# A change to a kernel

A Trainium2 kernel in raw Bass. Each change is traced through the code before it is run; then its result is given, and at the end why.

## The inputs

From the reference program:

~~~python
D_MODEL = 1024
BATCH = 1
SEQ = 1024
DEPTH = 1
SSM_GROUP = 16
SSM_STATE = 64
SSM_WIDTH = D_MODEL // 2
SSM_GROUPS = SSM_WIDTH // SSM_GROUP
HEAD_DIM = 64
ATTN_PATTERNS = ((128, 1), (512, 4), (2048, 16))
N_PATTERNS = len(ATTN_PATTERNS)
HEADS_PER_PATTERN = (D_MODEL // 2) // HEAD_DIM
N_ATTN_HEADS = N_PATTERNS * HEADS_PER_PATTERN
ATTN_WIDTH = N_ATTN_HEADS * HEAD_DIM
ATTN_OUT = HEADS_PER_PATTERN * HEAD_DIM
BLOCK = 128
N_IN = SSM_WIDTH + 3 * ATTN_WIDTH + 2 * D_MODEL
D_FF = 2816
CONV_WIDTH = 3
EPS = 1e-6
kernel_name = "hybrid_s5_dilated_attn_convffn"
_drawn_inputs = setup_inputs
def setup_inputs(seed: int = 0) -> dict:
    key = jax.random.key(seed)
    ks = jax.random.split(key, 24)
    f32 = jnp.float32
    def nrm(k, shape, scale):
        return jax.random.normal(k, shape, f32) * scale
    gp = (DEPTH, SSM_GROUPS, SSM_STATE)
    return {
        'x': nrm(ks[0], (BATCH, SEQ, D_MODEL), 1.0),
        'norm_mix_g': 1.0 + nrm(ks[1], (DEPTH, D_MODEL), 0.02),
        'w_in': nrm(ks[2], (DEPTH, D_MODEL, N_IN), D_MODEL ** -0.5),
        'ssm_lambda_re': -0.5 * jnp.exp(nrm(ks[3], gp, 0.05)),
        'ssm_lambda_im': jnp.broadcast_to(jnp.pi * jnp.arange(SSM_STATE, dtype=f32), gp) + nrm(ks[4], gp, 0.01),
        'ssm_log_dt': jax.random.uniform(ks[5], (DEPTH, SSM_GROUPS), f32, math.log(1e-3), math.log(1e-1)),
        'ssm_b_re': nrm(ks[6], (DEPTH, SSM_GROUPS, SSM_STATE, SSM_GROUP), (2 * SSM_GROUP) ** -0.5),
        'ssm_b_im': nrm(ks[7], (DEPTH, SSM_GROUPS, SSM_STATE, SSM_GROUP), (2 * SSM_GROUP) ** -0.5),
        'ssm_c_re': nrm(ks[8], (DEPTH, SSM_GROUPS, SSM_GROUP, SSM_STATE), SSM_STATE ** -0.5),
        'ssm_c_im': nrm(ks[9], (DEPTH, SSM_GROUPS, SSM_GROUP, SSM_STATE), SSM_STATE ** -0.5),
        'ssm_d': nrm(ks[10], (DEPTH, SSM_WIDTH), 1.0),
        'glu_w_val': nrm(ks[11], (DEPTH, SSM_WIDTH, D_MODEL), SSM_WIDTH ** -0.5),
        'glu_w_gate': nrm(ks[12], (DEPTH, SSM_WIDTH, D_MODEL), SSM_WIDTH ** -0.5),
        'q_norm_g': 1.0 + nrm(ks[13], (DEPTH, HEAD_DIM), 0.02),
        'k_norm_g': 1.0 + nrm(ks[14], (DEPTH, HEAD_DIM), 0.02),
        'w_attn_up': nrm(ks[15], (DEPTH, ATTN_OUT, D_MODEL), ATTN_OUT ** -0.5),
        'w_out': nrm(ks[16], (DEPTH, D_MODEL, D_MODEL), D_MODEL ** -0.5),
        'norm_ffn_g': 1.0 + nrm(ks[17], (DEPTH, D_MODEL), 0.02),
        'ffn_w_gate': nrm(ks[18], (DEPTH, D_MODEL, D_FF), D_MODEL ** -0.5),
        'ffn_w_up': nrm(ks[19], (DEPTH, D_MODEL, D_FF), D_MODEL ** -0.5),
        'ffn_conv_w': nrm(ks[20], (DEPTH, CONV_WIDTH, D_FF), CONV_WIDTH ** -0.5),
        'ffn_conv_b': nrm(ks[21], (DEPTH, D_FF), 0.01),
        'ffn_w_down': nrm(ks[22], (DEPTH, D_FF, D_MODEL), D_FF ** -0.5),
    }
def setup_inputs(seed=0):
    import zlib
    import numpy as np
    out = dict(_drawn_inputs(seed))
    spreads = {}
    factors = {'norm_mix_g': 6.747,
     'ssm_lambda_re': 8.0,
     'ssm_lambda_im': 2.804,
     'ssm_log_dt': 2.904,
     'ssm_b_re': 3.929,
     'ssm_b_im': 3.977,
     'ssm_c_re': 3.93,
     'ssm_c_im': 4.009,
     'q_norm_g': 8.0,
     'k_norm_g': 8.0,
     'norm_ffn_g': 3.701,
     'ffn_conv_b': 8.0}
    for name, (base, spread) in spreads.items():
        noise = np.random.default_rng([zlib.crc32(name.encode()), seed]).standard_normal(out[name].shape)
        drawn = base * np.exp(spread * noise) if base else spread * noise
        out[name] = __import__('jax').numpy.asarray(drawn.astype(out[name].dtype))
    for name, factor in factors.items():
        out[name] = (out[name] * factor).astype(out[name].dtype)
    return out
~~~

## The kernel

This version passes the check below. Parts that the changes do not touch are left out, as marked.

~~~python
from contextlib import ExitStack
import numpy as np
import concourse.bass as bass
from concourse import mybir
F32 = mybir.dt.float32
F32R = mybir.dt.float32r
ALU = mybir.AluOpType
ACT = mybir.ActivationFunctionType
P = 128
T = 1024
D = 1024
KC = D // P
HT = 512
DH = 64
HEADS = 8
HP = HEADS // 2
DIL = (1, 4, 16)
NPAT = len(DIL)
# ... lines 19 to 50 left out
        self.eng, self.sem, self.base, self.n = eng, sem, 0, 0
# ... lines 52 to 61 left out
def bass_hybrid_block(nc, xT, wblocks, wup, masks, consts, gmix, gffn, gqk, lam, bmat, cmat, dsk, cw, smallc, out):
    ctx = ExitStack()
    with ctx:
        def sem(name):
            return ctx.enter_context(nc.semaphore(name))
# ... lines 67 to 75 left out
        sb = tensors(ctx)
        cst_s = sb("cst_s", [P, 3, P])
        ident, blk_ones, ones = cst_s[:, 0], cst_s[:, 1], cst_s[:, 2]
# ... lines 79 to 91 left out
        sb = tensors(ctx)
# ... lines 93 to 99 left out
        sb = tensors(ctx)
# ... lines 101 to 111 left out
            mag8 = sb("mag8", [P, NGROUP])
        sb = tensors(ctx)
        rs1 = sb("rs1", [P, T])
        sb("over_tables", [P, 672])
        h_stack = ExitStack()
        sb = tensors(h_stack)
        hhi = sb("hhi", [P, KC, T], F32R)
        hlo = sb("hlo", [P, KC, T], F32R)
        with ExitStack() as s:
            sb = tensors(s)
            qkv_t = [[sb(f"{x}{g}", [P, T]) for x in ("qn", "kn", "vv")] for g in range(2)]
            sp = sb("sp", [P, 4, 2, 256])
            ptr = sb("ptr", [P, 2, HT])
            vt = sb("vt", [P, T])
            qkv_t.append([sb(f"{x}2", [P, T]) for x in ("qn", "kn", "vv")])
            qn, kn = ([t[i] for t in qkv_t] for i in range(2))
            vv = [t[2][:].rearrange("p (c d) -> p c d", d=P) for t in qkv_t]
            run_n = sb("run_n", [P, T])
            run_z = sb("run_z", [P, T])
            num = sb("num", [P, T])
            ab_h0 = sb("ab_h0", [P, 2, HT])
            t_num = sb("t_num", [P, 2, HT])
            t_z = sb("t_z", [P, HT])
        with ExitStack() as s:
            sb = tensors(s)
            x0 = sb("x0", [P, KC, T])
        with ExitStack() as s:
# ... lines 139 to 144 stand in the diff
            negm = sb("negm", [P, 8, 2])
            den = sb("den", [P, 8, 2])
            utmp = sb("utmp", [P, CH, NCH])
            rtmp = sb("rtmp", [P, 2, GB, NCH // 2])
            hx = sb("hx", [P, T])
            with ExitStack() as s_prep:
                sb = tensors(s_prep)
                lam_s = sb("lam_s", [P, 3, NGROUP])
                pr = sb("pr", [P, 12, NGROUP])
                er = sb("er", [P, 9, NGROUP])
                ei = sb("ei", [P, 9, NGROUP])
                mg = sb("mg", [P, 9, NGROUP])
            with ExitStack() as s_ab:
                ab_h1 = tensors(s_ab)("ab_h1", [P, 2, HT])
            ab = (ab_h0, ab_h1)
        with ExitStack() as s:
            sb = tensors(s)
            tb = sb("tb", [P, GB, CH, GC])
            gp = sb("gp", [P, GB, CH, GC])
            gg = sb("gg", [P, GB, CH + 1, GC])
            ttmp = sb("ttmp", [P, GB, CH + 1, GC])
            b_in = sb("b_in", [P, 2, GB, GC])
            c_in = sb("c_in", [P, 2, GB, GC])
            uu = sb("uu", [P, GB, NCH])
            sb("pad_uu", [P, 2 * P])
            ohi = sb("ohi", [P, HP, T], F32R)
            olo = sb("olo", [P, HP, T], F32R)
# ... lines 172 to 219 left out
        h_stack.close()
        with ExitStack() as s:
            sb = tensors(s)
            thi = sb("thi", [P, 4, KC // 2, HT], F32R)
            tlo = sb("tlo", [P, 4, KC // 2, HT], F32R)
        with ExitStack() as s:
            sb = tensors(s)
            sb("over_t2", [P, 2 * T])
            dhi0 = sb("dhi0", [P, T], F32R)
            dlo0 = sb("dlo0", [P, T], F32R)
            x1r = sb("x1r", [P, KC, T])
            osb = sb("osb", [P, KC // 2, T])
            fhi = sb("fhi", [P, 2, T], F32R)
            flo = sb("flo", [P, 2, T], F32R)
            ff = sb("ff", [P, NF, T])
        dhi, dlo = (dhi0, whi[1]), (dlo0, wlo[1])
        stat = [hx[:], rtmp[:].rearrange("p a g k -> p (a g k)")]
        bank = [ctx.enter_context(nc.psum_tensor(f"bank{i}", [P, HT], F32)) for i in range(8)]
        b_proj, b_nb, b_s, b_t, b_o = bank[0:2], bank[2], bank[3:5], bank[5], bank[6:8]
        loaded = [sem(f"loaded{i}") for i in range(2)]
        hi_done, lo_done = sem("hi_done"), sem("lo_done")
        groups = sem("groups")
        gm_in, gq_in, gqk_done, xadd_done, gpre = (sem(x) for x in ("gm_in", "gq_in", "gqk_done", "xadd_done", "gpre"))
        const_in, cst_in, small_in, lam_in, x_in = sem("const_in"), sem("cst_in"), sem("small_in"), sem("lam_in"), [sem(f"x_in{i}") for i in range(KC)]
        dve_c, act_c, pool_c, waits = sem("dve_c"), sem("act_c"), sem("pool_c"), sem("waits")
        xsq_done, rs_done, ssx_done = sem("xsq_done"), sem("rs_done"), sem("ssx_done")
# ... lines 246 to 251 stand in the diff
        mask_in = [sem(f"mask_in{g}") for g in range(NPAT)]
        mt_done, dt_done, m_read, d_read, ab_exp, merged, stat_done = (
            sem(x) for x in ("mt_done", "dt_done", "m_read", "d_read", "ab_exp", "merged", "stat_done"))
        z_sum, rz_done, ab_in = sem("z_sum"), sem("rz_done"), sem("ab_in")
        o_ready, pool_dma, u_out = sem("o_ready"), sem("pool_dma"), sem("u_out")
        o_in, osplit = [sem(f"o_in{i}") for i in range(HP - 1)], sem("osplit")
        sg_done, zb_done = sem("sg_done"), sem("zb_done")
        zb_out = [sem(f"zb_out{i}") for i in range(2)]
        bc_in, tb_done, gt_done, gp_done = sem("bc_in"), sem("tb_done"), sem("gt_done"), sem("gp_done")
        tr_done, w1_done, kt_done, m_in = (sem(x) for x in ("tr_done", "w1_done", "kt_done", "m_in"))
        u_in, rt_in, v_done, state_done, y_done, y_ev, y_out = (
            sem(x) for x in ("u_in", "rt_in", "v_done", "state_done", "y_done", "y_ev", "y_out"))
        mm_zero = sem("mm_zero")
        y_in, ydu, yg_done, ysplit_hi, ysplit = [sem(f"y_in{i}") for i in range(HP)], sem("ydu"), sem("yg_done"), sem("ysplit_hi"), sem("ysplit")
        sga_done, sgt_done, zb_in, z_done = (sem(x) for x in ("sga_done", "sgt_done", "zb_in", "z_done"))
        zs_hi, zs_lo = sem("zs_hi"), sem("zs_lo")
        t2_done, kt_ev, ln_done = sem("t2_done"), sem("kt_ev"), sem("ln_done")
        xr_in = [sem(f"xr_in{i}") for i in range(2)]
        x1_done, x1_out = sem("x1_done"), sem("x1_out")
        hx_done, hhi_done, h_lo = sem("hx_done"), sem("hhi_done"), sem("h_lo")
        cv_done, gelu_done, ff_done = (sem(x) for x in ("cv_done", "gelu_done", "ff_done"))
        gs_done, tap_done = sem("gs_done"), sem("tap_done")
        tsc_done, tadd_done, thi_done, tlo_done = (sem(x) for x in ("tsc_done", "tadd_done", "thi_done", "tlo_done"))
        t_in = [sem(f"t_in{i}") for i in range(2)]
        pair_in = [sem(f"pair_in{i}") for i in range(2)]
        hi_p, lo_p, prod = sem("hi_p"), sem("lo_p"), sem("prod")
# ... lines 278 to 299 left out
        def by_residue(ap, g, h):
            dil = DIL[g]
            n = T // dil
            return ap.rearrange("p (r i) -> p i r", r=dil)[:, h * n // 2:(h + 1) * n // 2, :]
        def natural(ap, g, h):
            dil = DIL[g]
            v = ap.rearrange("p (i r) -> p r i", r=dil)
            return half(ap, h).rearrange("p (r i) -> p r i", r=1) if dil == 1 else v[:, h * dil // 2:(h + 1) * dil // 2, :]
        def split2(ap, g):
            dil = DIL[g]
# ... lines 310 to 506 left out
        def _(pool):
            chain = Chain(pool, pool_c)
            def lo(n, par, cols=1024):
                pool.wait_ge(hi_done, n + 1)
                pool.tensor_tensor(wlo[par][:, 0:cols], raw[par][:, 0:cols], whi[par][:, 0:cols].bitcast(F32),
                                   ALU.subtract).then_inc(lo_done, 1)
            link, tt = chain.link, pool.tensor_tensor
            def cmul(dr, di, ar, ai, br, bi, tmp):
                link(tt(dr, ar, br, ALU.mult))
                link(tt(tmp, ai, bi, ALU.mult))
                link(tt(dr, dr, tmp, ALU.subtract))
# ... lines 518 to 537 left out
            def ssm_ratio():
# ... lines 539 to 547 left out
                link(tt(pr[:, 11], pr[:, 11], pr[:, 9], ALU.subtract))
# ... lines 549 to 594 left out
            def qk_scale(n, g, b, gi):
                pool.wait_ge(rn_done, 4 * n + gi + 1)
                pool.wait_ge(pev, 2 * (b + gi // 2) + gi % 2 + 1)
                dst = by_residue((qn if gi < 2 else kn)[g][:, :], g, gi % 2)
                src = rn[:, gi % 2, :].rearrange("p (i r) -> p i r", r=DIL[g])
# ... lines 600 to 625 left out
            def weigh(a, ag, hp, h):
                nm = natural(num[:, :], ag, h)
                pool.wait_ge(d_read, 2 * a + h + 2)
                pool.tensor_tensor(nm, nm, split2(t_num[:, h, :], ag), ALU.add).then_inc(merged, 1)
            def normalise(ag, hp, h):
                nm = natural(num[:, :], ag, h)
                pool.wait_ge(merged, hpc(hp, ag) + h + 3)
# ... lines 633 to 672 left out
            pool.sem_inc(merged, 2)
# ... lines 674 to 727 left out
            def rest(i, u, u_par):
                pool.wait_ge(hi_p, SLOTS * u + i)
                pool.tensor_tensor(piece[i][1], weights(u_par)[i], piece[i][0].bitcast(F32), ALU.subtract).then_inc(lo_p, 1)
            for i in range(1, SLOTS + 1):
                rest(i, 0, 0)
            for i in range(1, SLOTS + 1):
                rest(i, 1, 1)
            with pool.Fori(1, NU // 2) as i2:
                for p in range(2):
                    for i in range(1, SLOTS + 1):
                        rest(i, 2 * i2 + p, p)
            def lo_down(n, par):
                pool.wait_ge(hi_done, n + 1)
                pool.tensor_tensor(dlo[par][:], raw[par][:], dhi[par][:].bitcast(F32), ALU.subtract).then_inc(lo_done, 1)
            with pool.Fori(0, 11) as j:
                lo_down(B_D + 2 * j, 0)
                lo_down(B_D + 2 * j + 1, 1)
        @block.tensor
        def _(pe):
            def mm3(ps, par, w0, k_list, hi, lo_, h, start, stop):
                for k in k_list:
                    c = w0(k)
                    a, b, x, y = whi[par][:, c:c + P], wlo[par][:, c:c + P], half(hi[:, k, :], h), half(lo_[:, k, :], h)
                    nc.tensor.matmul(ps, a, x, start=start and k == k_list[0], stop=False)
                    nc.tensor.matmul(ps, a, y, start=False, stop=False)
                    last = nc.tensor.matmul(ps, b, x, start=False, stop=stop and k == k_list[-1])
                return last
            def cols(k):
                return k * P
# ... lines 757 to 764 stand in the diff
                    nc.tensor.matmul(b_o[1][:, 0:2 * P], ident, cst_s[:, 1:3], start=True, stop=True)
                for k in range(KC + LAG):
                    if k < KC:
                        if k == 0:
                            ready(0)
                        pe.wait_ge(h_lo, k + 1)
                        for h in range(2):
                            last = mm3(b_proj[h][:], 0, cols, [k], hhi, hlo, h, k == 0, k == KC - 1)
                            if k == KC - 1:
                                last.then_inc(groups, 1)
                    c = k - LAG
                    if c == 0:
                        ready(1)
                    if c >= 0:
                        for h in range(2):
                            last = mm3(b_s[h][:], 1, cols, [c], hhi, hlo, h, c == 0, c == KC - 1)
                            if c == KC - 1:
                                last.then_inc(groups, 1)
                    if k == KC - 1:
                        pe.wait_ge(xadd_done, KC - 1)
                        for h, bk in enumerate((b_t, b_nb)):
                            nc.tensor.matmul(bk[:], ones, half(utmp[:].rearrange("p j k -> p (j k)"), h),
                                             start=True, stop=True).then_inc(ssx_done, 1)
                ready(2)
                for i in range(4):
                    h, part = i // 2, i % 2
# ... lines 791 to 793 left out
                    if i:
                        pe.wait_ge(ln_done, i)
                    sum_squares(0, i)
# ... lines 797 to 808 left out
                if part == 1:
                    last.then_inc(groups, 1)
            def slot(n, g, b, a, ag, hp):
                par0 = {0: 0, 1: 1, 2: 0}.get(g)
                for j in range(12):
                    if n is None and j < 4:
                        quarter(B_U3, 1, j)
                    if n is None and j in GB0_STEPS:
                        quarter(B_E1, 0, GB0_STEPS.index(j))
                    if n is not None:
                        blk, h, part = j // 4, j // 2 % 2, j % 2
                        if part == 0:
                            if h == 0:
                                ready(b + blk)
                            pe.wait_ge(pev, 2 * (b + blk) + h - 1)
                        last = mm3(b_proj[h][:], (par0 + blk) % 2, cols, range(4 * part, 4 * part + 4), hhi, hlo, h,
                                   part == 0, part == 1)
                        if part == 1:
                            last.then_inc(groups, 1)
                    if a is not None:
                        if j in (0, 1):
                            if j == 0:
                                pe.wait_ge(m_read, 2 * a + 1)
                                pe.wait_ge(ln_done, 4 * a + 4)
                                pe.wait_ge(pev, vgroups(ag, hp))
                            else:
                                pe.wait_ge(vev_done, 2 * a + 1)
# ... lines 836 to 848 stand in the diff
                        if h:
                            pe.wait_ge(m_read, 2 * a + 2)
                        elif n is not None:
                            pe.wait_ge(ln_done, 4 * n + 4)
                        for s_ in range(4):
                            last = nc.tensor.transpose(b_nb[:, s_ * P:(s_ + 1) * P], stat[h][:, s_ * P:(s_ + 1) * P], ident)
                        last.then_inc(mt_done, 1)
                    if a is not None and j in (10, 11):
                        h = j - 10
                        if h:
                            pe.wait_ge(d_read, 2 * a + 2)
                        else:
                            pe.wait_ge(tev, 8 * a + 8)
                        for s_ in range(4):
                            last = nc.tensor.transpose(b_t[:, s_ * P:(s_ + 1) * P], stat[h][:, HT + s_ * P:HT + (s_ + 1) * P], ident)
                        last.then_inc(dt_done, 1)
                    if a is not None:
                        if j in (0, 2, 4, 6):
                            if j == 0:
                                pe.wait_ge(nrm_done, 4 * a + 4)
                            else:
                                pe.wait_ge(smx_done, 4 * a + j // 2)
                            for s_ in (j, j + 1):
                                s0 = keys(ag, s_)
                                for x in range(2):
                                    r = slice(DH * x, DH * (x + 1))
                                    last = nc.tensor.matmul(b_s[x][:, 256 * (s_ % 2) + s0:256 * (s_ % 2) + 256],
                                                            qn[ag][r, s_ * P:(s_ + 1) * P],
                                                            kn[ag][r, (s_ - 1) * P + s0:(s_ + 1) * P], start=True, stop=True)
                            last.then_inc(s_done, 1)
                        if j in (4, 6, 8, 10):
                            for s_ in (j - 4, j - 3):
                                if s_ == 0:
                                    pe.wait_ge(vev_done, 2 * a + 2)
                                pe.wait_ge(tev, 8 * a + s_ + 1)
                                k0 = keys(ag, s_) // P
                                for x in range(2):
                                    r = slice(DH * x, DH * (x + 1))
                                    for kb in range(k0, 2):
                                        c = (2 * x + kb) * P
                                        last = nc.tensor.matmul(b_o[s_ // 4][r, (s_ % 4) * P:(s_ % 4 + 1) * P], vv[ag][:, s_ - 1 + kb, r],
                                                                ptr[:, s_ % 2, c:c + P], start=kb == k0, stop=kb == 1)
                                last.then_inc(pv_done, 1)
                        if 2 <= j < 10:
                            s_ = j - 2
                            pe.wait_ge(exp_done, 8 * a + s_ + 1)
                            if s_ == 0:
                                pe.wait_ge(d_read, 2 * a + 1)
                            else:
                                pe.wait_ge(tev, 8 * a + s_)
                            for x in range(2):
                                for kb in range(keys(ag, s_) // P, 2):
# ... lines 901 to 906 stand in the diff
            def tables(it, first=False):
                pe.wait_ge(tb_done, it + 1)
                if not first:
                    pe.wait_ge(y_ev, 2 * it)
                for sub in range(2):
                    for q4 in range(4):
                        gl = 4 * sub + q4
                        last = nc.tensor.transpose(bank[4 + sub][:, q4 * P:(q4 + 1) * P], tb[:, gl].rearrange("p n c -> p (n c)"), ident)
                    last.then_inc(tr_done, 1)
            def taps(it):
                pe.wait_ge(gt_done, it + 1)
                for sub in range(2):
                    for q4 in range(4):
                        gl = 4 * sub + q4
                        last = nc.tensor.matmul(bank[6 + sub][0:GC, q4 * P:(q4 + 1) * P], tb[:, gl, 0, :],
                                                gg[:, gl, 0:CH].rearrange("p n c -> p (n c)"), start=True, stop=True)
                last.then_inc(kt_done, 1)
            def chunk_inputs(it):
                pe.wait_ge(w1_done, 2 * it + 2)
                pe.wait_ge(kt_ev, it + 1)
                pe.wait_ge(u_in, 16 * CH * (it + 1))
                for sub in range(2):
                    for q4 in range(4):
                        gl = 4 * sub + q4
                        nc.tensor.matmul(bank[4 + 2 * sub][:, q4 * P:(q4 + 1) * P], w1[:, gl], uu[:, gl], start=True, stop=True)
                        last = nc.tensor.matmul(bank[5 + 2 * sub][:, q4 * P:(q4 + 1) * P], w1p[:, gl], uu[:, gl], start=True, stop=True)
                    last.then_inc(v_done, 1)
# ... lines 934 to 1145 left out
        def _(act):
            def exp_ln_set():
                act.add_instruction(mybir.InstLoadActFuncSet(
                    name=nc.get_next_instruction_name(), engine=act.engine, act_func_set_id=EXP_LN_SET))
            chain = Chain(act, act_c)
            act.dma_start(cst_s[:], consts).then_inc(cst_in, 16)
            exp_ln_set()
            act.dma_start(gq[:], gqk).then_inc(gq_in, 16)
            act.wait_ge(lam_in, 16)
            act.activation(pr[:, 0], lam_s[:, 2], ACT.Exp).then_inc(prep_a, 1)
            act.wait_ge(prep_b, 1)
            act.activation(pr[:, 6], pr[:, 4], ACT.Sin)
            act.activation(pr[:, 7], pr[:, 5], ACT.Sin).then_inc(prep_a, 1)
            act.wait_ge(gm_in, 16)
            for k in range(KC):
                act.wait_ge(x_in[k], 16)
                act.activation(hhi[:, k, :], x0[:, k, :], ACT.Copy, scale=gm[:, k:k + 1]).then_inc(hhi_done, 1)
                if k >= 3:
                    act.wait_ge(xadd_done, k - 2)
                x2 = (sq, rn)[k % 2][:].rearrange("p a t -> p (a t)") if k else utmp[:].rearrange("p j k -> p (j k)")
                act.activation(x2, x0[:, k, :], ACT.Square).then_inc(xsq_done, 1)
            exp_ln_set()
            for dst, src in ((gf, gffn), (dsk_s, dsk)):
                act.dma_start(dst[:], src).then_inc(const_in, 16)
            act.wait_ge(small_in, 16)
            def rms(rs, banks, n):
                for h in range(2):
                    act.wait_ge(ssx_done, n + h + 1)
                    chain.link(act.activation(half(rs[:], h), banks[h][:], ACT.Ln, scale=1.0 / D, bias=epsc))
# ... lines 1175 to 1184 stand in the diff
                    act.wait_ge(nrm_done, 4 * n + gi - 1)
                act.activation(rn[:, gi % 2, :], b_nb[:], ACT.Ln, scale=1.0 / DH, bias=epsc).then_inc(ln_done, 1)
                act.wait_ge(ln_done, 4 * n + gi + 1)
                if gi >= 2:
                    act.activation(rn[:, gi % 2, :], rn[:, gi % 2, :], ACT.Exp, scale=-0.5).then_inc(rn_done, 1)
                    return
                act.activation(rn[:, gi % 2, :], rn[:, gi % 2, :], ACT.Exp, scale=-0.5).then_inc(rq_done, 1)
                act.wait_ge(rq_done, 2 * n + gi + 1)
                act.activation(rn[:, gi % 2, :], rn[:, gi % 2, :], ACT.Copy, scale=gq[:, 0:1]).then_inc(rn_done, 1)
            def first():
                act.wait_ge(gqk_done, 1)
                for n in range(1, 9):
                    last = act.activation(mg[:, n], pr[:, 1], ACT.Exp, scale=float(n))
                last.then_inc(prep_a, 1)
                rms(rs0, (b_t, b_nb), 0)
                square(0, 0, 0, 0)
                for gi in range(4):
                    if gi < 3:
                        square(0, 0, 0, gi + 1)
                    rnorm(0, gi, gi >= 2)
            def ublock(hp, n):
                pass
            def reciprocal_z(hp, ag, h):
                nz = natural(run_z[:, :], ag, h)
                act.wait_ge(z_sum, 2 * hp + h + 1)
                chain.link(act.activation(nz, nz, ACT.Ln))
                act.activation(nz, nz, ACT.Exp, scale=-1.0).then_inc(rz_done, 1)
# ... lines 1212 to 1229 left out
                            last.then_inc(exp_done, 1)
                    if a is not None and j == 8 and hp < HP - 1:
                        act.dma_start(mask[ag][:], masks[ag, hp + 1]).then_inc(mask_in[ag], 16)
                    if a is not None and ag and j >= 10:
                        h = j - 10
                        act.wait_ge(ab_in, 4 * hp + 2 * (ag - 1) + h + 1)
                        act.activation(ab[h][:], ab[h][:], ACT.Exp).then_inc(ab_exp, 1)
                        if ag == NPAT - 1 and h:
                            reciprocal_z(hp, ag, 0)
                    if a and ag == 0 and j == 3:
                        reciprocal_z(hp - 1, NPAT - 1, 1)
            stage_a(act, first, slot, ublock)
            def sigmoid_b(it, p, h):
                act.wait_ge(gpre, 4 * it + 2 * p + h + 1)
                act.activation(half(zb[p][:], h), half(zb[p][:], h), ACT.Sigmoid).then_inc(sg_done, 1)
            def e1(it, first=False, last=False):
                if first:
                    act.wait_ge(u_out, 16 * HP + 1)
                else:
                    act.wait_ge(y_out, 16 * CH * it)
                for sub in range(2):
                    act.wait_ge(tr_done, 2 * it + sub + 1)
                    v = bank[4 + sub][:].rearrange("p (g s) -> p g s", s=P)
                    r = slice(4 * sub, 4 * sub + 4)
                    act.activation(w1[:, r], v, ACT.Copy)
                    act.activation(w1p[:, r, 0:NST], v[:, :, NST:], ACT.Copy)
                    act.activation(w1p[:, r, NST:], v[:, :, 0:NST], ACT.Copy, scale=-1.0).then_inc(w1_done, 1)
                if not first:
                    sigmoid_b(it, 0, 0)
                act.wait_ge(kt_done, it + 1)
                act.activation(kt[:, 0:4], bank[6][0:GC, :].rearrange("p (g s) -> p g s", s=P), ACT.Copy)
                act.activation(kt[:, 4:8], bank[7][0:GC, :].rearrange("p (g s) -> p g s", s=P), ACT.Copy).then_inc(kt_ev, 1)
                if first:
                    for h in range(2):
                        sigmoid_b(0, 1, h)
                else:
                    sigmoid_b(it, 0, 1)
                act.wait_ge(kt_ev, it + 1)
                if first:
                    act.wait_ge(mm_zero, 1)
                for n in range(CH):
                    j = CH - 1 - n
                    act.dma_start(mm_[GC * n:GC * (n + 1), :, GC * j:], kt[:, :, 0:P - GC * j]).then_inc(m_in, 16)
                for h in range(2):
                    if not first:
                        sigmoid_b(it, 1, h)
                    if h:
                        continue
                    for sub in range(2):
                        act.wait_ge(y_done, 2 * it + sub + 1)
                        act.activation(w1p[:, 4 * sub:4 * sub + 4], bank[4 + sub][:].rearrange("p (g s) -> p g s", s=P),
                                       ACT.Copy).then_inc(y_ev, 1)
                    act.wait_ge(y_ev, 2 * it + 2)
                    for i in range(CH):
                        act.dma_start(y_scr.rearrange("(b g c) (i k) -> i b c g k", g=GB, c=GC, k=NCH)[i, it],
                                      w1p[GC * i:GC * (i + 1)]).then_inc(y_out, 16)
            act.sem_inc(sg_done, 2)
            for h in range(2):
                sigmoid_b(0, 0, h)
# ... lines 1289 to 1321 left out
            for k in range(KC):
# ... lines 1323 to 1325 left out
                for h in range(2):
                    if k >= 3 and h == 0:
                        act.wait_ge(acc_done, k - 1)
                    act.activation(half((sqb1[:, k % 2, :] if k else ssq[:]), h), half(x1[:, k % XR, :], h), ACT.Square).then_inc(xsq_done, 1)
# ... lines 1330 to 1417 left out
        def _(dve):
            V = nc.vector
            chain = Chain(dve, dve_c)
            link = chain.link
            TT = V.tensor_tensor
            def hi(n, par, cols=1024, need=None):
# ... lines 1424 to 1426 left out
                V.tensor_copy(whi[par][:, 0:cols], raw[par][:, 0:cols]).then_inc(hi_done, 1)
# ... lines 1428 to 1448 left out
            link(V.tensor_scalar(pr[:, 3], pr[:, 2], 1.0 / two_pi, big, ALU.mult, ALU.add))
            link(V.tensor_scalar(pr[:, 3], pr[:, 3], -big, None, ALU.add))
            link(V.scalar_tensor_tensor(pr[:, 4], pr[:, 3], -c1, pr[:, 2], ALU.mult, ALU.add))
            link(V.scalar_tensor_tensor(pr[:, 4], pr[:, 3], -c2, pr[:, 4], ALU.mult, ALU.add))
            link(V.tensor_scalar(pr[:, 4], pr[:, 4], 3.1415925, -3.1415925, ALU.min, ALU.max))
            V.tensor_scalar(pr[:, 5], pr[:, 4], 0.5, None, ALU.mult).then_inc(prep_b, 1)
# ... lines 1455 to 1457 left out
            V.reciprocal(pr[:, 3], pr[:, 2]).then_inc(rden_done, 1)
            dve.wait_ge(gq_in, 16)
            V.tensor_scalar(gq[:, 0:1], gq[:, 0:1], gq[:, 1:2], DH ** -0.5, ALU.mult, ALU.mult).then_inc(gqk_done, 1)
            hi(0, 0)
            dve.wait_ge(gm_in, 16)
            for k in range(KC):
                dve.wait_ge(hhi_done, k + 1)
                V.scalar_tensor_tensor(hlo[:, k, :], x0[:, k, :], gm[:, k:k + 1], hhi[:, k, :].bitcast(F32),
                                       ALU.mult, ALU.subtract).then_inc(h_lo, 1)
# ... lines 1467 to 1473 left out
                TT(acc, acc, (sq, rn)[k % 2][:].rearrange("p a t -> p (a t)"), ALU.add).then_inc(xadd_done, 1)
# ... lines 1475 to 1488 left out
            def merge_max(a, ag, hp, h):
                dve.wait_ge(mt_done, 2 * a + h + 1)
                nn, ps = natural(run_n[:, :], ag, h), split2(b_nb[:], ag)
                if ag == 0:
                    V.tensor_copy(nn, ps).then_inc(m_read, 1)
# ... lines 1494 to 1497 left out
                dve.wait_ge(merged, 4 * hp + 2 * (ag - 1) + h + 1)
                dve.wait_ge(m_read, 2 * a + h + 1)
                link(TT(up, nn, ps, ALU.subtract))
                TT(nn, nn, ps, ALU.min).then_inc(m_read, 1)
                link(V.tensor_scalar(down, up, -1.0, 0.0, ALU.mult, ALU.min))
                V.tensor_scalar(up, up, 0.0, None, ALU.min).then_inc(ab_in, 1)
            def merge_psum(a, ag, hp, h):
                nm, nz = natural(num[:, :], ag, h), natural(run_z[:, :], ag, h)
                dve.wait_ge(pv_done, 8 * a + 4 * h + 4)
                dve.wait_ge(dt_done, 2 * a + h + 1)
                if ag == 0:
                    if h == 0:
                        dve.wait_ge(pool_dma, 16 * (hp + 1))
                    V.tensor_copy(nm, split2(b_o[h][:], ag))
                    V.tensor_copy(nz, split2(b_t[:], ag)).then_inc(d_read, 1)
                    return
                dve.wait_ge(ab_exp, 4 * hp + 2 * (ag - 1) + h + 1)
                TT(t_num[:, h, :], b_o[h][:], ab[h][:, 1, :], ALU.mult)
                TT(t_z[:], b_t[:], ab[h][:, 1, :], ALU.mult).then_inc(d_read, 1)
            def merge_z(a, ag, hp, h):
                if ag == 0:
                    return
                nz = natural(run_z[:, :], ag, h)
                link(TT(nz, nz, split2(ab[h][:, 0, :], ag), ALU.mult))
                dve.wait_ge(d_read, 2 * a + h + 2)
                link(TT(nz, nz, split2(t_z[:], ag), ALU.add))
                if ag == NPAT - 1:
                    dve.sem_inc(z_sum, 1)
            def gate_in(it, p, h, bk=None):
                dve.wait_ge(groups, 2 * (B_E1 + (4 * it + 2 * p if not isinstance(it, int) or it else p)) + h + 1)
                if not isinstance(it, int) or it:
                    dve.wait_ge(zb_out[p], 16 * it)
                TT(half(zb[p][:], h), (bk or bank[h])[:], half(rs0[:], h), ALU.mult).then_inc(gpre, 1)
            def evict(g, b, gi, ps):
                dve.wait_ge(groups, 2 * (b + gi // 2) + gi % 2 + 1)
# ... lines 1533 to 1539 stand in the diff
                hi(3, 1, need=4)
                evict(0, 0, 2, b_s[0])
# ... lines 1542 to 1547 stand in the diff
                for j in range(12):
                    if n is not None and j % 4 == 0 and (j or a is None):
                        k = j // 4
# ... lines 1551 to 1556 stand in the diff
                    if a is not None and j in (0, 2, 4, 6):
                        if j == 0:
                            dve.wait_ge(mask_in[ag], 16 * (hp + 1))
                        dve.wait_ge(s_done, 4 * a + j // 2 + 1)
                        dve.sem_inc(waits, 1)
                        dve.wait_ge(h_lo, KC)
                        for s_ in (j, j + 1):
                            s0 = keys(ag, s_)
                            for x in range(2):
                                last = V.tensor_tensor_reduce(out=sp[:, s_ % 4, x, s0:], in0=b_s[x][:, 256 * (s_ % 2) + s0:256 * (s_ % 2) + 256],
                                                              in1=mask[ag][:, x, s0:], scale=1.0, scalar=-3e38, op0=ALU.add, op1=ALU.max,
                                                              accum_out=mx[:, s_ % 2, x:x + 1])
                        link(last)
                        V.tensor_scalar(negm[:, j:j + 2, :], mx[:], -1.0, None, ALU.mult).then_inc(smx_done, 1)
                    if a and (ag < 2 or n is None) and j == 0:
                        merge_psum(a - 1, (ag + 2) % 3, hp - (ag == 0), 1)
                    if a is not None and j == 11:
                        merge_psum(a, ag, hp, 0)
                    if n is not None and j % 2 and (j > 1 or a is None):
                        evict(g, b, j // 2, b_proj[j // 2 % 2])
                    if n is not None and a is not None and j == 1:
                        hi(b + 1, (par0 + 1) % 2, need=2 * b)
                    if a and (ag < 2 or n is None) and j == 1:
                        merge_z(a - 1, (ag + 2) % 3, hp - (ag == 0), 1)
                    if n is None and j == 0:
                        hi(B_E1, 0, need=2 * B_U3)
                    if n is None and j in (2, 4):
# ... lines 1584 to 1586 left out
                    if a is not None and j in (8, 9):
                        h = j - 8
                        dve.wait_ge(exp_done, 8 * a + 4 * h + 4)
                        for i, x in enumerate((negm, den)):
                            last = V.tensor_copy(half(stat[h], i).rearrange("p (s h d) -> p s h d", h=2, d=DH),
# ... lines 1592 to 1604 left out
                if n is None:
                    for q in range(HP - 1):
                        dve.wait_ge(o_in[q], 16)
                        link(V.tensor_copy(ohi[:, q, :], o_st[:, q % 2, :]))
                        TT(olo[:, q, :], o_st[:, q % 2, :], ohi[:, q, :].bitcast(F32), ALU.subtract).then_inc(osplit, 1)
# ... lines 1610 to 1612 left out
            link(V.tensor_copy(ohi[:, HP - 1, :], num[:]))
            TT(olo[:, HP - 1, :], num[:], ohi[:, HP - 1, :].bitcast(F32), ALU.subtract).then_inc(osplit, 1)
            dve.wait_ge(osplit, HP)
            V.memset(mm_[:], 0.0).then_inc(mm_zero, 1)
            link(V.memset(zz[:, :, 0], 0.0))
# ... lines 1618 to 1632 left out
            def scan(it):
                for gl in range(GB):
                    d = mag8[:].rearrange("p (b g) -> p b g", g=GB)[:, it][:, gl:gl + 1]
                    last = V.tensor_tensor_scan(zz[:, gl, 1:], d.broadcast_to([P, NCH - 1]), ww[:, gl, 0:NCH - 1], 0.0, ALU.mult, ALU.add)
# ... lines 1637 to 1639 left out
            def y_du(q):
                dve.wait_ge(y_in[q], 32)
                V.scalar_tensor_tensor(yraw[:, q, :], uraw[:, q, :], dsk_s[:, q:q + 1], yraw[:, q, :], ALU.mult, ALU.add).then_inc(ydu, 1)
            def y_lo(q):
                dve.wait_ge(ysplit_hi, q + 1)
                TT(ylo[:, q, :], gt[:, q % 2, :], yhi[:, q, :].bitcast(F32), ALU.subtract).then_inc(ysplit, 1)
# ... lines 1646 to 1681 left out
            def z_lo(k):
                dve.wait_ge(zs_hi, k + 1)
                TT(hlo[:, k, :], zt[:, k, :], hhi[:, k, :].bitcast(F32), ALU.subtract).then_inc(zs_lo, 1)
# ... lines 1685 to 1706 left out
            for m in range(KC):
# ... lines 1708 to 1721 left out
                V.scalar_tensor_tensor(quarter_of(m, 1), x1[:, m % XR, :].rearrange("p (h t) -> p h t", h=2), gf[:, m:m + 1],
                                       quarter_of(m, 0).bitcast(F32), ALU.mult, ALU.subtract).then_inc(h_lo, 1)
            link(V.memset(gbuf[:, :, 0:2], 0.0))
            def t_adds(c):
                dve.wait_ge(tsc_done, c + 1)
                b11, b12, b21, b22 = (tbuf[c % 2][:, i, h * HT:(h + 1) * HT] for i in range(2) for h in range(2))
                link(TT(b22, b22, b12, ALU.subtract))
                link(TT(b12, b12, b11, ALU.subtract))
                link(TT(b11, b11, b22, ALU.add))
                TT(b21, b21, b11, ALU.subtract).then_inc(tadd_done, 1)
            def t_lo(c):
                dve.wait_ge(thi_done, c + 1)
                for i in range(2):
                    last = TT(tlo[:, 2 * i:2 * i + 2, c, :], tbuf[c % 2][:, i, :].rearrange("p (h t) -> p h t", h=2),
                              thi[:, 2 * i:2 * i + 2, c, :].bitcast(F32), ALU.subtract)
                last.then_inc(tlo_done, 1)
            def s_adds(i2, p, first=False):
# ... lines 1739 to 1746 left out
                TT(st[:, S_3], w[I_A11], w["A21"], ALU.subtract).then_inc(s_added, 1)
                dve.wait_ge(s_added, 4 * u + 1)
                TT(st[:, S_2], st[:, S_1], w[I_A11], ALU.subtract).then_inc(s_added, 1)
                dve.wait_ge(s_added, 4 * u + 3)
                TT(st[:, S_4], w[I_A12], st[:, S_2], ALU.subtract).then_inc(s_added, 1)
            def conv(f2, p):
                w = conv_w(f2, p)
                dve.wait_ge(tap_done, 2 * f2 + p + 1)
                link(V.scalar_tensor_tensor(cv[:], gbuf[:, p, 1:T + 1], w[:, 1:2], cv[:], ALU.mult, ALU.add))
                V.scalar_tensor_tensor(cv[:], gbuf[:, p, 0:T], w[:, 0:1], cv[:], ALU.mult, ALU.add).then_inc(cv_done, 1)
# ... lines 1757 to 1820 left out
            def hi_down(n, par):
                dve.wait_ge(loaded[par], 16 * ring_use(n, par))
                V.tensor_copy(dhi[par][:], raw[par][:]).then_inc(hi_done, 1)
            def fsplit(idx, j2, c, first=False):
# ... lines 1825 to 1827 left out
                link(V.tensor_copy(fhi[:, c, :], src))
                TT(flo[:, c, :], src, fhi[:, c, :].bitcast(F32), ALU.subtract).then_inc(fs_lo, 1)
# ... lines 1830 to 1887 left out
def bias_tables():
# ... lines 1889 to 1893 left out
    for g, dil in enumerate(DIL):
# ... lines 1895 to 1966 left out
~~~

## The check

Each version is built for the chip and then run in the instruction-level simulator with its race detector on. The run must end, and the outputs must be finite and agree with the reference within bounds. A version can fail by a data race, a semaphore race, a deadlock, NaN or inf, wrong values, a read of memory that it has not written, or a refusal by the build. The simulator fills memory that was never written with NaN and refuses most reads of bytes that still belong to an earlier tile.

## Change 1, to the kernel above

~~~diff
--- before.py
+++ after.py
@@ -139,6 +139,9 @@
             sb = tensors(s)
             sb("over_a", [P, 9 * T + T + 2 * T + 4 * T + 4 * HT + HT])
             mask = [sb(f"mask{g}", [P, 2, 256]) for g in range(NPAT)]
+            sql = sb("sql", [P, HT], F32R)
+            sqh = sb("sqh", [P, HT], F32R)
+            ones_r = sb("ones_r", [P, P], F32R)
             sq = sb("sq", [P, 2, HT])
             rn = sb("rn", [P, 2, HT])
             mx = sb("mx", [P, 2, 2])
@@ -246,6 +249,7 @@
         prep_a, prep_b = sem("prep_a"), sem("prep_b")
         rot_done, rt_out = sem("rot_done"), sem("rt_out")
         rq_done, rden_done = sem("rq_done"), sem("rden_done")
+        sql_done, ones_done = sem("sql_done"), sem("ones_done")
         pev, sq_done, ss_done, rn_done, nrm_done = (sem(x) for x in ("pev", "sq_done", "ss_done", "rn_done", "nrm_done"))
         vt_done, vev_done = sem("vt_done"), sem("vev_done")
         s_done, smx_done, exp_done, t_done, tev, pv_done = (sem(x) for x in ("s_done", "smx_done", "exp_done", "t_done", "tev", "pv_done"))
@@ -757,8 +761,9 @@
             def ready(n):
                 pe.wait_ge(lo_done, n + 1)
             def sum_squares(n, gi):
-                pe.wait_ge(sq_done, 4 * n + gi + 1)
-                nc.tensor.matmul(b_nb[:], blk_ones, sq[:, gi % 2, :], start=True, stop=True).then_inc(ss_done, 1)
+                pe.wait_ge(sql_done, 4 * n + gi + 1)
+                nc.tensor.matmul(b_nb[:], ones_r[:], sqh[:], start=True, stop=False)
+                nc.tensor.matmul(b_nb[:], ones_r[:], sql[:], start=False, stop=True).then_inc(ss_done, 1)
             def first():
                 pe.wait_ge(cst_in, 16)
                 for i in range(NWARM):
@@ -836,13 +841,6 @@
                             for c in range(4):
                                 last = nc.tensor.transpose(b_nb[:, c * P:(c + 1) * P], vt[:, (4 * j + c) * P:(4 * j + c + 1) * P], ident)
                             last.then_inc(vt_done, 1)
-                    if n is not None and j in (2, 4, 6, 8):
-                        gi = (j - 2) // 2
-                        if gi == 0:
-                            pe.wait_ge(vev_done, 2 * a + 2)
-                        else:
-                            pe.wait_ge(ln_done, 4 * n + gi)
-                        sum_squares(n, gi)
                     if a is not None and j in (9, 11):
                         h = (j - 9) // 2
                         pe.wait_ge(stat_done, 2 * a + h + 1)
@@ -901,6 +899,13 @@
                                     c = (2 * x + kb) * P
                                     last = nc.tensor.transpose(b_t[:, c:c + P], sp[:, s_ % 4, x, kb * P:(kb + 1) * P], ident)
                             last.then_inc(t_done, 1)
+                    if n is not None and j in (2, 4, 6, 8):
+                        gi = (j - 2) // 2
+                        if gi == 0:
+                            pe.wait_ge(vev_done, 2 * a + 2)
+                        else:
+                            pe.wait_ge(ln_done, 4 * n + gi)
+                        sum_squares(n, gi)
             def vgroups(ag, hp):
                 return 20 * hp + {0: 6, 1: 12, 2: 18}[ag]
             stage_a(pe, first, slot, ublock)
@@ -1175,10 +1180,11 @@
                     act.activation(half(rs[:], h), half(rs[:], h), ACT.Exp, scale=-0.5).then_inc(rs_done, 1)
             def square(n, g, b, gi):
                 act.wait_ge(pev, 2 * (b + gi // 2) + gi % 2 + 1)
-                if gi >= 2:
-                    act.wait_ge(ss_done, 4 * n + gi - 1)
-                act.activation(sq[:, gi % 2, :].rearrange("p (i r) -> p i r", r=DIL[g]),
-                               by_residue((qn if gi < 2 else kn)[g][:, :], g, gi % 2), ACT.Square).then_inc(sq_done, 1)
+                if gi:
+                    act.wait_ge(ss_done, 4 * n + gi)
+                x = by_residue((qn if gi < 2 else kn)[g][:, :], g, gi % 2)
+                act.activation(sqh[:].rearrange("p (i r) -> p i r", r=DIL[g]), x, ACT.Square)
+                act.activation(sq[:, gi % 2, :].rearrange("p (i r) -> p i r", r=DIL[g]), x, ACT.Square).then_inc(sq_done, 1)
             def rnorm(n, gi, free):
                 act.wait_ge(ss_done, 4 * n + gi + 1)
                 if free:
@@ -1533,7 +1539,14 @@
                 dst = (qn[g], kn[g], vt)[gi // 2]
                 src, rs = (x.rearrange("p (i r) -> p i r", r=DIL[g]) for x in (ps[:], half(rs0[:], gi % 2)))
                 TT(by_residue(dst[:, :], g, gi % 2), src, rs, ALU.mult).then_inc(pev, 1)
+            def square_lo(n, gi):
+                dve.wait_ge(sq_done, 4 * n + gi + 1)
+                if n or gi:
+                    dve.wait_ge(ss_done, 4 * n + gi)
+                TT(sql[:], sq[:, gi % 2, :], sqh[:].bitcast(F32), ALU.subtract).then_inc(sql_done, 1)
             def first():
+                dve.wait_ge(cst_in, 16)
+                V.tensor_copy(ones_r[:], blk_ones).then_inc(ones_done, 1)
                 dve.wait_ge(rs_done, 2)
                 evict(0, 0, 0, b_proj[0])
                 evict(0, 0, 1, b_proj[1])
@@ -1542,6 +1555,8 @@
                 evict(0, 0, 3, b_s[1])
                 evict(0, 0, 4, b_o[0])
                 evict(0, 0, 5, b_o[1])
+                for gi in range(4):
+                    square_lo(0, gi)
                 dve.wait_ge(const_in, 16 * 2)
             def slot(n, g, b, a, ag, hp):
                 par0 = {0: 0, 1: 1, 2: 0}.get(g)
@@ -1551,6 +1566,8 @@
                         hi(b + k + 1, (par0 + k + 1) % 2, need=2 * (b + k))
                     if n is not None and a is not None and j == 1:
                         evict(g, b, 0, b_proj[0])
+                    if n is not None and j in (2, 4, 6, 8):
+                        square_lo(n, j // 2 - 1)
                     if a is not None and j < 2:
                         dve.wait_ge(vt_done, 2 * a + j + 1)
                         V.tensor_copy(vv[ag][:, 4 * j:4 * j + 4, :].rearrange("p c d -> p (c d)"), b_nb[:]).then_inc(vev_done, 1)
~~~

### Trace

1. The diff in order.
- SBUF: adds `sql`, `sqh` [P, HT] F32R and `ones_r` [P, P] F32R after the masks.
- Semaphores: adds `sql_done`, `ones_done`.
- PE `sum_squares`: waits on `sql_done`, then runs two matmuls into `b_nb`, `ss_done` on the second.
- PE `slot`: the sum_squares block for j in (2, 4, 6, 8) moves behind the transposes of j.
- ACT `square`: waits on `ss_done` for every gi > 0, writes `sqh`, then `sq`, `sq_done` on the second.
- DVE: adds `square_lo`; `first()` fills `ones_r` and runs four `square_lo` calls after its six evictions; `slot` runs one at j = 2, 4, 6, 8.

2. Space. The growth is 2048 + 2048 + 512 = 4608 bytes per partition. The tensors above the additions shift. In the overlay with `tb`, `gp`, `ohi`, `olo`, the last of these ends at T + T + 1152 + 1152 + 256 + 256 + T + 256 + 4T + 4T = 14T words. `over_a` spans 18.5T words, so the new tensors lie above the end of `olo`. The allocations in lines 67 to 111 are partly left out, so a full total cannot be formed. It stays an open risk.

3. Operands. `sqh` is written by ACT as F32R, `sql` and `ones_r` by DVE as F32R. PE reads all three from SBUF into one bank, 512 columns. `hhi` is an F32R output of ACT and `hlo` one of DVE, so these are the same kinds of operand. `start=True` then `start=False` adds the second product to the first, with no other group in `b_nb` between them. Block ones times (`sqh` + `sql`) restores the fp32 square sum. The arithmetic holds.

4. Is `ones_r` written before PE reads it, given that nothing waits on `ones_done`? DVE issues `tensor_copy(ones_r...)` after `wait_ge(cst_in, 16)`, ahead of every `square_lo`. PE waits on `sql_done`, incremented by a later DVE instruction. The Trainium skill's PSUM page calls the VectorE and ScalarE queues strict FIFO, so the copy precedes that increment. The same reasoning covers `sqh`, whose write stands before the ACT instruction that raises `sq_done`.

5. Can single-buffered `sqh` be overwritten early? For n = 0, gi = 1, `square` waits for `ss_done` >= 1, raised by the matmuls for gi = 0. For gi = 3 it waits for 3. For n = 1, gi = 0 there is no wait in `square`, but `rnorm(0, 3)` on the same queue waited for `ss_done` >= 4. `sql` is guarded by `wait_ge(ss_done, 4 * n + gi)` in DVE. `sq` half 0 is rewritten at gi = 2 after `ss_done` >= 2, which implies that DVE consumed gi = 0. These closures hold.

6. Do the new DVE waits close a cycle in the first block? The start of each queue is run by hand. PE `first()` computes block 0 into `b_proj` and block 1 into `b_s`, raising `groups` by 2 each, so `groups` = 4. It then runs `ready(2)` and the loop `for i in range(4)`, with `h, part = i // 2, i % 2`, and each trip holds `sum_squares(0, i)`. Lines 791 to 793 are left out. They stand inside this loop after `h, part` is computed, and the only users of these two values can be there or in the lines after `sum_squares`. The results evicted from `b_o[0]` and `b_o[1]` belong to h = 0 and h = 1.

7. At i = 0, h = 0 and part = 0. `sum_squares(0, 0)` executes `pe.wait_ge(sql_done, 1)`. Nothing behind it on PE can issue until then. The values h = 1 first occur at i = 2, and part = 1 for h = 0 at i = 1. Both trips lie behind this wait.

8. Who raises `sql_done` to 1? Only `square_lo(0, 0)` on DVE. The added loop stands after `evict(0, 0, 4, b_o[0])` and `evict(0, 0, 5, b_o[1])`. With g = 0, b = 0, gi = 4, `evict` runs `dve.wait_ge(groups, 2 * (0 + 2) + 0 + 1)` = 5; for gi = 5 the value is 6. DVE is therefore held until block 2 has finished a group.

9. Could the hidden lines finish block 2 before i = 0's `sum_squares`? The group for h = 1 needs h = 1, which is i >= 2, so count 6 cannot be met there. If block 2's first half is split by `part`, as in `slot`, even count 5 comes only at i = 1. Either way one eviction in front of `square_lo(0, 0)` waits for work behind `sum_squares(0, 0)`.

10. Did the old code have this edge? It waited on `sq_done`, raised by ACT after `pev` >= 1, and `evict(0, 0, 0)` raises that with no need of block 2. So the old wait was independent of DVE's later evictions. The new wait is not. ACT cannot help either: after `square(0, 0, 0, 0)` it reaches `square(0, 0, 0, 1)` and waits for `ss_done` >= 1, which PE owes.

11. The steady slot, briefly. At j = 2, DVE's `square_lo(n, 0)` needs `sq_done`, which depends on `evict(g, b, 0)` at j = 1. PE moved its sum of squares behind the transposes of the same j, so DVE's later score reduction at j is reached only through s_done issued earlier. No sure fault is visible there; part of ACT's slot is left out.

12. Weighing. Space is a possible build refusal that the printed lines do not establish. The cycle is met on every schedule: PE at `sql_done` >= 1, DVE at `groups` >= 5 (or 6 at the latest), ACT at `ss_done` >= 1. The forecast is a deadlock in the first block.

Verdict before the run: it deadlocks (chance of passing: 4 in 100).

### Result

The version deadlocked.

~~~text
DeadlockException: Deadlock detected!
simulate(): machine quiescent with 41 timeline(s) still parked — deadlock:
  core 0 I-1910: parked on SemWait { wait: SyncWait { sync_type: semaphore, id: 135, ant_name: Some("sql_done"), wait_mode: sem_ge_imm, wait_value: Some(1), wait_reg: None }, receive_overhead_ns: 29 }
  core 0 I-77: parked on SemWait { wait: SyncWait { sync_type: semaphore, id: 103, ant_name: Some("lo_done"), wait_mode: sem_ge_imm, wait_value: Some(5), wait_reg: None }, receive_overhead_ns: 0 }
  core 0 I-790: parked on SemWait { wait: SyncWait { sync_type: semaphore, id: 140, ant_name: Some("rn_done"), wait_mode: sem_ge_imm, wait_value: Som
~~~

## Trying a fix

Steps 7 to 9 found this fault. I-1910, parked on `sql_done` >= 1, is PE's `sum_squares(0, 0)`; the only supplier sits behind `evict(0, 0, 4)` and `evict(0, 0, 5)`. The repair must run the `square_lo` calls before both. The `rn_done` line is cut.

~~~diff
--- before.py
+++ after.py
@@ -1554,8 +1554,8 @@
                 evict(0, 0, 2, b_s[0])
                 evict(0, 0, 3, b_s[1])
+                for gi in range(4):
+                    square_lo(0, gi)
                 evict(0, 0, 4, b_o[0])
                 evict(0, 0, 5, b_o[1])
-                for gi in range(4):
-                    square_lo(0, gi)
                 dve.wait_ge(const_in, 16 * 2)
             def slot(n, g, b, a, ag, hp):
~~~

All four `square_lo` calls now need only the first four evictions, ACT's squares and PE's earlier sums. The chain alternates `sq_done`, `sql_done`, `ss_done`, `ln_done` without needing `groups` >= 5. PE's later matmuls into `b_o` and the last evictions then follow. The remaining risk is a second fault: ACT's partly hidden slot may reach `rnorm` before an exponential that PE's moved sums now await, or the shifted tensors may meet a new overlap. A pass is likelier than not. Chance of passing: 70 in 100.

The patched version failed with a data race.

~~~text
RaceCondition: Single-core race (core 0)
WRITE(kt) without proper synchronization with prior op READ(ab_h1) which is Pool instruction #327, but this WRITE is only synchronized with Pool instructions through #320.
Prior Instruction I-1409 :  PL TensorTensor wait:S[ab_exp]>=16 out=[dt.float32@num_set+8:[[1024, 128], [1, 8], [16, 64]]] in=[dt.float32@num_set+8:[[1024, 128], [1, 8], [16, 64]], dt.float32@ab_h1_set:[[1024, 128], [1, 512]]] op=AluOpType.mult  update:S[pool_c]++1
Current Instruction I-8984 : ACT Activation wait:S[kt_done]>=1 out=[dt.float32@kt_set:[[1024, 16], [1, 512]]] in=[dt.float32@bank6_set:[[512, 16], [1, 512]], 0, 1, 0] func=ActivationFunctionType.Copy 
~~~

### A second try, on top of the first

The first deadlock is gone: the run now reaches ACT's first `kt` write, where a fault that it hid shows. `sql`, `sqh` and `ones_r` stand before `sq`, so they push `ab_h1` up by 512 + 512 + 128 = 1152 words, likely onto `kt`, whose allocation is left out. Pool's last multiply by `ab_h1` is #327; ACT knows Pool only through #320, and `kt_done` >= 1 does not cover it. The old addresses needed no such edge. The repair must restore them. Behind `mg` nothing printed moves: the preparation tensors take (3 + 12 + 27) * 32 = 1344 words and `ab_h1` reuses 1024 of them. An added wait would cover `kt` alone, not the other shifted tensors.

~~~diff
--- before.py
+++ after.py
@@ -140,7 +140,4 @@
             sb("over_a", [P, 9 * T + T + 2 * T + 4 * T + 4 * HT + HT])
             mask = [sb(f"mask{g}", [P, 2, 256]) for g in range(NPAT)]
-            sql = sb("sql", [P, HT], F32R)
-            sqh = sb("sqh", [P, HT], F32R)
-            ones_r = sb("ones_r", [P, P], F32R)
             sq = sb("sq", [P, 2, HT])
             rn = sb("rn", [P, 2, HT])
@@ -158,4 +155,7 @@
                 ei = sb("ei", [P, 9, NGROUP])
                 mg = sb("mg", [P, 9, NGROUP])
+                ones_r = sb("ones_r", [P, P], F32R)
+                sql = sb("sql", [P, HT], F32R)
+                sqh = sb("sqh", [P, HT], F32R)
             with ExitStack() as s_ab:
                 ab_h1 = tensors(s_ab)("ab_h1", [P, 2, HT])
~~~

`ab_h1` and every tensor before it regain their old addresses, so the overlap of Pool's read of `ab_h1` with ACT's write of `kt` goes. The top of this stack stays where the failing build had it, 1344 + 1152 words above `hx`. The new tensors may lie under `kt` instead, but their last readers are DVE and PE before `sql_done` and `ss_done`, and ACT writes `kt` after the later `kt_done` of PE. A hidden tensor written during attention at those addresses remains the risk; a pass is likelier. Chance of passing: 77 in 100.

The patched version passed the check.

The run confirms that both faults are gone; the patched version was not run on a chip. The patch cures them and gives up no part of the change. Try 2's "likely onto `kt`" is borne out by the race message, which reports the two tensors on shared bytes; where `kt` starts stays unprinted. "must run the `square_lo` calls before both" is too strong: the printed lines require only `square_lo(0, 0)` and `square_lo(0, 1)` ahead of `evict(0, 0, 5)`, since work with h = 1 lies behind `sum_squares(0, 1)`; what else has to stand ahead of an eviction rests on left-out lines. "would cover `kt` alone" is false: an ACT wait orders ACT's later writes too, so "must restore them" falls.

## Why change 1 failed

Two rules decide the case. The code gives the first: each queue passes its waits in order, and here two waits need each other. Before the change `sum_squares` waited on `sq_done`, which ACT could raise after the first eviction, with no need of block 2. A chip would hang too, since the Trainium skill's page on debugging hangs names an unsatisfiable set of semaphore waits as a usual cause; not run there.

The second run gives the other rule. Two tensors in stacks opened one after the other may share bytes, and then the later writer has to be ordered behind the last use of those shared bytes through the earlier tensor, on whatever engine that use runs. Before the change the addresses kept ACT's write of `kt` apart from Pool's last read of `ab_h1`, with no wait that covered that read. Three tensors placed in front of others took that protection away, though no line that touches either tensor was edited.

The trace in hindsight. The forecast was right, and by the real cause. Steps 8 and 9 decided it: `groups` stands at 4, eviction 5 needs 6, and that count lies behind `sum_squares(0, 0)`. Steps 6 and 9 touch left-out lines in PE's loop; count 6 follows from h = i // 2 alone, while the place of count 5 stays conditional there. The patched version puts all four `square_lo` calls ahead of both evictions, so it does not decide that place.

The result settles step 2's doubt about space: the build accepted the allocations. Step 2 notes that tensors shift and compares the new ones with one overlay, but no step asks whether a shifted tensor now shares bytes with one still in use. That was the second fault, which the deadlock hid. The single `sqh` and `sql` of step 5 and the unwaited `ones_done` of step 4 remain in the patched version, which passes.

To carry over. When a matmul's operand gains a producer on another engine, list the waits already in front of that producer on its queue, and check that none needs work that the matmul's engine issues after the new wait. When new tensors go in front of old ones, check also what each shifted tensor now overlaps in later stacks, and which wait orders the two.
